# A change to a kernel

A Trainium2 kernel in Tile. Each change is traced through the code before it is run; then its result is given, and at the end why.

## The inputs

From the reference program:

~~~python
D_MODEL = 1024
BATCH = 1
SEQ = 512
DEPTH = 1
N_META = 16
BLOCK = 128
MLA_HEADS = 8
QK_NOPE = 64
QK_ROPE = 32
V_HEAD = 64
Q_LORA = 256
KV_LORA = 128
ROPE_THETA = 10000.0
MLA_WIDTH = MLA_HEADS * V_HEAD
CONV_CH = 512
CONV_K = 31
CONV_WIDTH = CONV_CH
MIX_WIDTH = MLA_WIDTH + CONV_WIDTH
IN_COLS = 2 * CONV_CH + Q_LORA + KV_LORA + QK_ROPE
N_KEYS = 128
N_EXPERTS = N_KEYS * N_KEYS
PEER_HEADS = 8
PEER_DK = 128
PEER_DK_HALF = PEER_DK // 2
PEER_TOPK = 16
PEER_CHUNK = 128
NORM_EPS = 1e-6
N_HEADS = 16
HEAD_DIM = 64
ATTN_WIDTH = N_HEADS * HEAD_DIM
KV_LATENT = 128
IDX_HEADS = 8
IDX_DIM = 64
TOPK_MAX = 256
Q_BLOCK = 128
RNN_WIDTH = 1024
RNN_BLOCKS = 16
RNN_BLOCK_DIM = RNN_WIDTH // RNN_BLOCKS
CONV_WIDTH_2 = 4
LRU_C = 8.0
SPLITS = (ATTN_WIDTH, KV_LATENT, IDX_HEADS * IDX_DIM, IDX_DIM, IDX_HEADS, ATTN_WIDTH, RNN_WIDTH, RNN_WIDTH, 2 * D_MODEL)
IN_WIDTH = sum(SPLITS)
_drawn_inputs = setup_inputs
def setup_inputs(seed=0):
    out = dict(first_inputs(seed))
    for name, value in second_inputs(seed + 1).items():
        if name != "x":
            out[name + "_2"] = value
    return out
def setup_inputs(seed=0):
    import zlib
    import numpy as np
    out = dict(_drawn_inputs(seed))
    spreads = {}
    factors = {'g_q': 3.404,
     'g_conv_ln': 2.803,
     'b_conv_ln': 3.157,
     'g_out_attn': 3.22,
     'g_out_conv': 3.092,
     'g_ffn_norm': 5.393,
     'norm_gain_2': 3.874,
     'b_merge_2': 28.15,
     'kv_norm_gain_2': 8.0,
     'idx_ln_gain_2': 5.772,
     'idx_ln_bias_2': 6.702,
     'conv_b_2': 7.345,
     'b_rg_a_2': 64.0,
     'b_rg_x_2': 64.0,
     'final_norm_gain_2': 31.141}
    for name, (base, spread) in spreads.items():
        noise = np.random.default_rng([zlib.crc32(name.encode()), seed]).standard_normal(out[name].shape)
        drawn = base * np.exp(spread * noise) if base else spread * noise
        out[name] = __import__('jax').numpy.asarray(drawn.astype(out[name].dtype))
    for name, factor in factors.items():
        out[name] = (out[name] * factor).astype(out[name].dtype)
    return out
~~~

## The kernel

This version passes the check below. Parts that the changes do not touch are left out, as marked.

~~~python
from contextlib import ExitStack
import numpy as np
import concourse.bass as bass
import concourse.tile as tile
from concourse import mybir
from concourse._compat import with_exitstack
F32 = mybir.dt.float32
F32R = mybir.dt.float32r
BF16 = mybir.dt.bfloat16
I32 = mybir.dt.int32
U32 = mybir.dt.uint32
AF = mybir.ActivationFunctionType
# ... lines 13 to 15 left out
D = 1024
KC = 8
S = 512
NT = 4
NM = 16
T = NM + S
EPS = 1e-6
NEG = -1.0e30
H1 = 8
H2 = 16
CONV_K = 31
ND = 3
TD = 128 * ND
# ... lines 29 to 35 stand in the diff
MOVED_SET = {(c, k) for c in (3,) for k in range(CONV_K)}
FIRST = (0, 1)
AFTER = {0: (2,), 2: (3,)}
SPREAD = (16, 16, 16, 16)
VECS = (("g_q", 2), ("g_kv", 1), ("conv_w", 4 * CONV_K), ("conv_b", 4), ("g_conv_ln", 4), ("b_conv_ln", 4),
# ... lines 41 to 46 left out
class Val:
    def __init__(self, ring=None, t=None):
        self.ring, self.t, self.slot, self.left, self.end, self.gives = ring, t, None, 0, 0.0, ()
class Ring:
    def __init__(self, tiles, hold=0):
        self.tiles, self.hold = tiles, hold
        self.free = [(0.0, k) for k in range(len(tiles))]
    def __call__(self):
        return Val(self)
class Order:
# ... lines 57 to 59 left out
    def op(self, eng, dur, fn, r=(), w=(), dma=None, bias=0):
        k = len(self.ops)
        opts = [(eng, dur)] if isinstance(eng, str) else list(zip(eng, dur))
        deps, vals = set(), []
        for x in r:
            deps.add(self.writer.get(x))
            self.readers.setdefault(x, []).append(k)
        for x in w:
            deps.add(self.writer.get(x))
            deps.update(self.readers.get(x, ()))
            self.writer[x] = k
            self.readers[x] = []
        deps -= {None, k}
        for x in list(r) + list(w):
            v = x[0] if isinstance(x, tuple) else x
            if v not in vals:
                vals.append(v)
                v.left += 1
        for d in deps:
            self.ops[d]["users"].append(k)
        self.ops.append(dict(n=k + bias, opts=opts, fn=fn, deps=deps, vals=vals, users=[], dma=dma))
    def run(self):
        ops, free, dma, order = self.ops, {}, 0.0, []
# ... lines 83 to 90 left out
        while ready:
# ... lines 92 to 119 left out
            if o["dma"]:
                dma = max(dma, o["t"] + 1.0) + o["dma"]
# ... lines 122 to 143 left out
def hybrid_mla_conv_peer_then_sparse_mla_rglru_kernel(ctx: ExitStack, tc: tile.TileContext, A, out, dbg=None):
    nc = tc.nc
    PE, DVE, ACT, POOL = nc.tensor, nc.vector, nc.scalar, nc.gpsimd
# ... lines 147 to 149 left out
    const = ctx.enter_context(tc.tile_pool(name="const", bufs=1, reuse_waits="tile"))
    dr = ctx.enter_context(tc.tile_pool(name="dr", bufs=1, space=bass.MemoryType.DRAM))
    sm = ctx.enter_context(tc.tile_pool(name="sm", bufs=8, reuse_waits="tile"))
    pss = {}
    def bank(name="ps"):
        return pss["ps"].tile([128, 512], F32, tag="ps", name=name)
# ... lines 156 to 158 left out
    POOL.iota(ii, pattern=[[1, 128]], base=0, channel_multiplier=-1)
    ident = const.tile([128, 128], F32, name="ident")
    DVE.tensor_scalar(ident, ii, 0.0, None, op0=ALU.is_equal)
# ... lines 162 to 164 left out
    DVE.tensor_scalar(cmask, ii, 0.0, NEG, op0=ALU.is_gt, op1=ALU.mult)
    onef = const.tile([128, 128], F32, name="onef")
    DVE.memset(onef, 1.0)
    mhalf = const.tile([128, 8], F32, name="mhalf")
    DVE.memset(mhalf, -0.5)
    vecs = const.tile([128, VEC_COLS], F32, name="vecs")
    junk = const.tile([128, 1024], BF16, name="junk")
# ... lines 172 to 181 left out
    def both(p, *idx):
        return (p[0][idx], p[1][idx])
    def rsqrt(dst, ss, scale, P=128):
# ... lines 185 to 188 left out
    def row_rstd(src, n, P=128):
# ... lines 190 to 197 left out
    def t_act(n):
        return 0.06 + n / 1200
    def t_dve(n, fast=1):
        return (n / fast + 62) / 960
# ... lines 202 to 208 left out
    class Phase(Order):
        def __init__(self, banks, psum):
            super().__init__(tc)
            self.bank = Ring([psum.tile([128, 512], F32, name=f"bank{k}") for k in range(banks)])
            self.raw, self.hi, self.lo = [Ring(x) for x in w_tiles]
        def load(self, dst, ap, src, nbytes, w=None, r=()):
            self.op("SP", 0.5, lambda e: nc.sync.dma_start(ap(), src), w=[w or dst], r=r, dma=nbytes / 360e3)
        def split(self, hi, lo, src, f, n, r, w, scale=None, flex=True, bias=0):
            def h(e):
                a, _, c = f()
# ... lines 219 to 230 left out
        def weights(self, src, cols=1024):
            raw, hi, lo = self.raw(), self.hi(), self.lo()
            self.load(raw, lambda: raw.t[:, :cols], src, 512 * cols)
            self.split(hi, lo, raw, lambda: (hi.t[:, :cols], lo.t[:, :cols], raw.t[:, :cols]), cols, [raw], [hi, lo])
            return hi, lo
        def mm(self, out, bank, n, l, r, start, stop, deps):
            self.op("PE", 3 * t_mm(n), lambda e: mm3(out(), l(), r(), start, stop), r=deps, w=[bank])
# ... lines 238 to 247 left out
        def project(self, src, x, bank=None):
            w = self.weights(src)
            bank = bank or self.bank()
# ... lines 251 to 257 left out
    keep = krt.enter_context(tc.tile_pool(name="keep", bufs=1, side="right", reuse_waits="tile"))
    xk = [keep.tile([128, KC, T], F32R, name=f"xk{k}") for k in range(2)]
    hres = dr.tile([128, NT, D], F32, name="hres")
    xgd = dr.tile([128, D], F32, name="xgd")
# ... lines 262 to 266 left out
    def first_half(P, j, x, deps, r_a):
        w, bk, a = P.weights(A["peer_ut"][j]), P.bank(), r_a()
        for c in range(KC):
            P.mm(lambda: bk.t[:, :TD], bk, TD, lambda c=c: both((w[0].t, w[1].t), slice(None), slice(128 * c, 128 * c + 128)),
                 lambda c=c: both(x(), slice(None), c, slice(0, TD)), c == 0, c == KC - 1, list(w) + deps(c))
        P.op("ACT", t_act(TD), lambda e: ACT.activation(a.t[:, :TD], bk.t[:, :TD], AF.Gelu), r=[bk], w=[a])
        return a
# ... lines 274 to 276 left out
    with ExitStack() as b1:
        pb = b1.enter_context(tc.tile_pool(name="pb", bufs=1, reuse_waits="tile"))
        pz = b1.enter_context(tc.tile_pool(name="ps1", bufs=1, space=PSUM, reuse_waits="tile"))
        P = Phase(6, pz)
        def ring(name, shape, dt, n):
            return Ring([pb.tile(shape, dt, name=f"{name}{k}") for k in range(n)])
# ... lines 283 to 286 left out
        r_f = Ring([d[:, k] for d in dbl for k in range(2)])
        r_f.free = [(0.0, k) for k in range(12, 20)]
# ... lines 289 to 291 left out
        r_st = ring("st", [128, 8], F32, 16)
# ... lines 293 to 307 left out
        def rstd(st, a, b, scale, n=128, k=1):
            P.op("DVE", 0.08, lambda e: DVE.tensor_scalar(st.t[:n, b:b + k], st.t[:n, a:a + k], scale, EPS, op0=ALU.mult,
                                                          op1=ALU.add), r=[(st, a)], w=[(st, b)])
            P.op("Pool", 0.5, lambda e: POOL.tensor_tensor(st.t[:n, b:b + k], st.t[:n, b:b + k], mhalf[:n, :k], op=ALU.pow),
                 w=[(st, b)])
        xs = [wide(k) for k in range(4)] + [wide(5)]
        gm = wide(4)
        X = r_x()
# ... lines 316 to 319 left out
        def wm_load(c2):
            raw = P.raw()
# ... lines 322 to 325 left out
        def load_x(i):
            n, _ = rows_of(i)
# ... lines 328 to 341 left out
        P.op("DVE", 0.2, lambda e: DVE.tensor_scalar(cw, vec("conv_w"), 0.5, None, op0=ALU.mult), r=[vV], w=[vcw])
# ... lines 343 to 347 left out
            P.op("DVE", t_dve(D), lambda e: DVE.scalar_tensor_tensor(x.t[:n], x.t[:n], st.t[:n, 1:2], gm.t[:n], op0=ALU.mult,
                                                                     op1=ALU.mult), r=[(st, 1), gm], w=[x])
# ... lines 350 to 352 left out
        def latents(i):
            (n, c0), b, st, cn, kt, t1, bt = rows_of(i), P.bank(), r_st(), r_f(), r_kt(), r_t1(), P.bank()
            for c in range(KC):
                P.mm(lambda: b.t[:n, :416], b, 416, lambda c=c: both(X.t, slice(None), c, slice(c0, c0 + n)),
                     lambda c=c: [wm[k][c // 4].t[:, 416 * (c % 4):416 * (c % 4) + 416] for k in range(2)],
                     c == 0, c == KC - 1, cols_of(X, c, [i]) + [(wm[k][c // 4], c // 2) for k in range(2)])
            if i < NT:
                P.op("ACT", t_act(256) + 0.1, lambda e: ACT.activation(cn.t[:, :256], b.t[:, :256], AF.Square,
                                                                       accum_out=st.t[:, 0:1]), r=[b], w=[(cn, 0), (st, 0)])
                rstd(st, 0, 2, 1.0 / 256)
                P.op("DVE", t_dve(256), lambda e: DVE.tensor_scalar(cn.t[:, :256], b.t[:, :256], st.t[:, 2:3], None,
                                                                    op0=ALU.mult), r=[b, (st, 2)], w=[(cn, 0)])
            P.op("ACT", t_act(128) + 0.1, lambda e: ACT.activation(cn.t[:n, 256:384], b.t[:n, 256:384], AF.Square,
                                                                   accum_out=st.t[:n, 1:2]), r=[b], w=[(cn, 1), (st, 1)])
            rstd(st, 1, 3, 1.0 / 128, n)
            P.op("DVE", t_dve(128), lambda e: DVE.tensor_scalar(cn.t[:n, 256:384], b.t[:n, 256:384], st.t[:n, 3:4], None,
                                                                op0=ALU.mult), r=[b, (st, 3)], w=[(cn, 1)])
            for q in range(2):
                P.op("DVE", t_dve(32), lambda e, q=q: DVE.tensor_tensor(
                    t1.t[:n, q], b.t[:n, 384:416].rearrange("p (a b) -> p a b", a=2),
                    cst[:n, i, None, 16 * q:16 * q + 16].to_broadcast([n, 2, 16]), op=ALU.mult), r=[b, vcst], w=[(t1, q)])
            for q in range(2):
                P.op("DVE", t_dve(32), lambda e, q=q: DVE.tensor_tensor(
                    kt.t[:n, 2:4, 16 * q:16 * q + 16], t1.t[:n, 0, q, None, :].to_broadcast([n, 2, 16]),
                    t1.t[:n, 1, 1 - q, None, :].to_broadcast([n, 2, 16]), op=ALU.add if q else ALU.subtract),
                    r=[(t1, 0), (t1, 1)], w=[kt])
            def turn_all(e):
                if i < NT:
                    for c in range(2):
                        PE.transpose(bt.t[:, 128 * c:128 * c + 128], cn.t[:, 128 * c:128 * c + 128], ident)
                PE.transpose(bt.t[:, 256:256 + n], cn.t[:n, 256:384], ident[:n, :n])
                PE.transpose(bt.t[:, 384:384 + n], kt.t[:n].rearrange("p a b -> p (a b)"), ident[:n, :n])
            P.op("PE", 0.44, turn_all, r=[(cn, 0), (cn, 1), kt], w=[bt])
            o = slice(c0, c0 + n)
            P.split(None, None, None, lambda: (CK[0].t[:, o], CK[1].t[:, o], bt.t[:, 256:256 + n]), n, [bt, vV],
                    [(CK[0], i), (CK[1], i)], scale=vec("g_kv"))
            P.split(None, None, None, lambda: (r_kT.tiles[0][0][64:, o], r_kT.tiles[0][1][64:, o], bt.t[64:, 384:384 + n]), n,
                    [bt], [(vkr, 0, i), (vkr, 1, i)], flex=False)
            if i < NT:
                oq = slice(128 * i, 128 * i + 128)
                for c in range(2):
                    P.split(None, None, None, lambda c=c: (CQ[c][0].t[:, oq], CQ[c][1].t[:, oq], bt.t[:, 128 * c:128 * c + 128]),
                            n, [bt, vV], [(CQ[c][0], i), (CQ[c][1], i)], scale=vec("g_q", c))
# ... lines 396 to 413 left out
                P.op("DVE", t_dve(264), lambda e, th=th, ba=ba, hf=hf: DVE.scalar_tensor_tensor(
                    hb[m].t[:, 14 + 264 * hf:278 + 264 * hf], th.t[:, :264], 1.0, ba.t[:, :264], op0=ALU.add, op1=ALU.mult),
                    r=[th, ba], w=[(hb[m], hf)])
# ... lines 417 to 421 left out
                P.op("DVE", t_dve(S), lambda e: DVE.tensor_scalar(a.t[:, :S], src(), w1, vec("conv_b", c), op0=ALU.mult,
                                                                  op1=ALU.add), r=r, w=[a], bias=bias)
# ... lines 424 to 426 left out
                P.op("Pool", t_pool(S), lambda e: POOL.tensor_add(a.t[:, :S], a.t[:, :S], t.t[:, :S]), r=[t], w=[a], bias=bias)
            else:
                P.op("DVE", t_dve(S), lambda e: DVE.scalar_tensor_tensor(a.t[:, :S], src(), w1, a.t[:, :S], op0=ALU.mult,
                                                                         op1=ALU.add), r=r, w=[a], bias=bias)
# ... lines 431 to 441 left out
        def head(hd, wq, v, ob):
# ... lines 443 to 448 left out
            P.op("DVE", t_dve(S), lambda e: DVE.tensor_mul(qf.t[:, :S], b.t, ropeq), r=[b, vrope], w=[qf])
# ... lines 450 to 457 left out
            def tile_of(i):
                n, Pt, d, bt = NM + 128 * (i + 1), r_f(), r_st(), P.bank()
# ... lines 460 to 476 left out
                P.op("DVE", t_dve(n), lambda e: DVE.tensor_reduce(d.t[:, 0:1], view(), op=ALU.max,
                                                                  axis=AX.XY if i == NT - 1 else AX.X, negate=True),
                     r=[sp], w=[(d, 0)])
                P.op("ACT", t_act(n) + 0.2, lambda e: ACT.activation(pv_(), view(), AF.Exp, bias=d.t[:, 0:1],
                                                                     accum_out=d.t[:, 1:2]), r=[sp, (d, 0)], w=[Pt, (d, 1)])
                P.op("DVE", 0.08, lambda e: DVE.reciprocal(d.t[:, 2:3], d.t[:, 1:2]), r=[(d, 1)], w=[(d, 2)])
                P.op(["Pool", "DVE"], [0.14 + n / 960, t_dve(n, 2) + 0.4], lambda e: ENG[e].tensor_scalar(
                    Pt.t[:, NM:n], Pt.t[:, NM:n], d.t[:, 2:3], 1.0, op0=ALU.mult, op1=ALU.mult), r=[(d, 2)], w=[Pt])
                P.op(["Pool", "DVE"], [0.16, t_dve(16, 2) + 0.2], lambda e: ENG[e].tensor_scalar(
                    pm[:, i, hd, :], Pt.t[:, :NM], d.t[:, 2:3], 1.0, op0=ALU.mult, op1=ALU.mult), r=[(d, 2), Pt], w=[(vpm, hd, i)])
# ... lines 487 to 513 left out
            P.op("Pool", 2.0, lambda e, k=k: POOL.tensor_copy(r_kT.tiles[1][k][64:], f32(r_kT.tiles[0][k][64:])),
                 r=[(vkr, k, i) for i in range(NT + 1)], w=[(vkr, k, "2")])
# ... lines 516 to 533 left out
            P.op("DVE", t_dve(128), lambda e, k=k: DVE.tensor_copy(
                REP[k].t[:, :128].rearrange("p (a b) -> p a b", a=H1), f32(CK[k].t[:, None, :NM]).to_broadcast([128, H1, NM])),
                r=[(CK[k], NT)], w=[REP[k]])
# ... lines 537 to 539 left out
        P.op("DVE", t_dve(S), lambda e: DVE.tensor_mul(hm.t[:, :S], hm.t[:, :S], bm_.t), r=[bm_], w=[hm])
# ... lines 541 to 551 left out
            P.op("DVE", t_dve(S), lambda e, at=at, bo=bo: DVE.tensor_add(at.t[:, :S], at.t[:, :S], bo.t), r=[bo], w=[at])
# ... lines 553 to 565 left out
            P.op("DVE", 0.08, lambda e: DVE.tensor_scalar(st.t[:, :4], bk.t[:, 0:8:2], scale, EPS, op0=ALU.mult, op1=ALU.add),
                 r=[bk], w=[st])
            P.op("Pool", 0.5, lambda e: POOL.tensor_tensor(st.t[:, :4], st.t[:, :4], mhalf[:, :4], op=ALU.pow), w=[st])
            return st
        def conv_norm():
# ... lines 571 to 575 left out
                P.op("DVE", t_dve(S), lambda e, a=a: DVE.scalar_tensor_tensor(a.t[:, :S], bk.t, -1.0 / 512, a.t[:, :S],
                                                                              op0=ALU.mult, op1=ALU.add), r=[bk], w=[a])
# ... lines 578 to 593 left out
            half = rstd4(sums(acc), 1.0 / 2048)
# ... lines 595 to 631 left out
        vhr, vxg = Val(t=hres), Val(t=xgd)
# ... lines 633 to 652 left out
        def scores_of(m, kw):
# ... lines 654 to 661 left out
            def pair_of_tiles(i2):
                b2, t, u = P.bank(), r_f(), r_f()
                for i in (i2, i2 + 1):
                    P.mm(lambda i=i: b2.t[:, 256 * (i - i2):256 * (i - i2) + 256], b2, 256,
                         lambda i=i: [x.t[:, 128 * i:128 * i + 128] for x in q],
                         lambda: both((kw[0].t, kw[1].t), slice(None), slice(256 * (m % 4), 256 * (m % 4) + 256)),
                         i == i2, i > i2, list(kw) + q)
                P.op("ACT", t_act(S), lambda e: ACT.copy(t.t[:, :S], b2.t), r=[b2], w=[t])
                four = [(sv[:, i2 + k // 2, m, k % 2], si[:, i2 + k // 2, m, k % 2], slice(128 * k, 128 * k + 128)) for k in range(4)]
# ... lines 671 to 683 left out
        for m in range(H1):
            if m % 4 == 0:
                kw = P.weights(A["peer_keys"][m // 4])
            scores_of(m, kw)
        for j in range(JC):
            ahead(P, j, lambda: XP.t, lambda c: cols_of(XP, c, range(ND)), r_f)
        if dbg is not None:
            for i in range(NT):
                for hf in range(2):
                    P.op("SP", 1.0, lambda e, i=i, hf=hf: nc.sync.dma_start(
                        dbg["h1"][:, i, 512 * hf:512 * hf + 512], hh[i][hf].t[:, :S]), r=[hh[i][hf]])
        P.run()
    NB = TD // 32
    gd = dr.tile([NB, 128, 128 * 32], F32, name="gd")
    xres = dr.tile([128, NT, D], F32, name="xres")
    kst = ExitStack()
    keep2 = kst.enter_context(tc.tile_pool(name="keep2", bufs=1, side="right", reuse_waits="tile"))
# ... lines 701 to 706 stand in the diff
    with ExitStack() as rt:
        pr = rt.enter_context(tc.tile_pool(name="pr", bufs=1, reuse_waits="tile"))
        pz = rt.enter_context(tc.tile_pool(name="ps2", bufs=1, space=PSUM, reuse_waits="tile"))
        P = Phase(8, pz)
        def ring(name, shape, dt, n):
            return Ring([pr.tile(shape, dt, name=f"{name}{k}") for k in range(n)])
        r_a, r_s, r_u = ring("a", [128, TD], F32, 3), ring("s", [128, 256], F32, 10), ring("u", [128, 128], U32, 3)
        r_c, r_c1, r_st = ring("c", [128, H1, 16, 16], F32, 3), ring("c1", [128, 4, 256], F32, 1), ring("st", [128, 8], F32, 4)
        r_g, r_o = ring("g", [128, 5, 128], F32, 2), ring("o", [128, 4, 128], F32, 10)
        r_sp = ring("sp", [128, 128, 32], F32, 2)
        i16 = pr.tile([128, 16], F32, name="i16")
        POOL.iota(i16, pattern=[[1, 16]], base=0, channel_multiplier=0, allow_small_or_imprecise_dtypes=True)
        iof = pr.tile([128, 128], F32, name="iof")
        POOL.iota(iof, pattern=[[1, 128]], base=0, channel_multiplier=0, allow_small_or_imprecise_dtypes=True)
        vgd = Val(t=gd)
# ... lines 722 to 725 left out
        def route(i):
# ... lines 727 to 729 left out
            P.op(LO, t_big, lambda e: ENG[e].tensor_tensor(
                cand.t, svi[:, :, 0, :, None].to_broadcast(big), svi[:, :, 1, None, :].to_broadcast(big), op=ALU.add), w=[cand])
# ... lines 732 to 745 left out
            st = r_st()
# ... lines 747 to 775 left out
        def dense_gates(i, srcs):
            bt, gt = P.bank(), r_g()
# ... lines 778 to 781 left out
            P.op("ACT", t_act(384), lambda e: ACT.copy(gt.t[:, :3].rearrange("p a b -> p (a b)"), bt.t[:, :384]), r=[bt], w=[gt])
            P.op("DVE", t_dve(256), lambda e: DVE.tensor_scalar(gt.t[:, 3:5].rearrange("p a b -> p (a b)"), bt.t[:, 128:384], -1.0, None,
                                                                op0=ALU.mult), r=[bt], w=[(gt, "n")])
            for blk in range(4):
# ... lines 786 to 788 left out
                P.op("SP", 0.5, lambda e, sp=sp, blk=blk: nc.sync.dma_start(gd[4 * i + blk], sp.t.rearrange("p a b -> p (a b)")),
                     r=[(sp, q) for q in range(8)], w=[(vgd, i, blk)], dma=5.8)
        def group(i, blk, q, gt, sp):
            oa, ob, bk, t0 = r_o(), r_o(), P.bank(), 32 * blk + 4 * q
            t4 = slice(t0, t0 + 4)
# ... lines 794 to 807 left out
            P.op("ACT", t_act(S), lambda e: ACT.copy(sp.t[:, :, 4 * q:4 * q + 4].rearrange("p j t -> p t j"),
                                                     bk.t.rearrange("p (t j) -> p t j", t=4)), r=[bk], w=[(sp, q)])
        js = iter(range(JC, J0))
        def some(n):
            for _ in range(n):
                j = next(js, None)
                if j is not None:
                    ahead(P, j, lambda: xk, lambda c: [], r_a)
        per = -(-(J0 - JC) // 7)
        for i in range(ND):
            srcs = route(i)
            some(per)
            dense_gates(i, srcs)
            some(per)
# ... lines 822 to 856 stand in the diff
            P.split(None, None, None, lambda: (cT[0][:, o], cT[1][:, o], bt.t[:, :128]), 128, [(bt, 0)],
                    [(vc, 0, i), (vc, 1, i)], scale=vec("kv_norm_gain_2"))
            P.op("DVE", t_dve(128), lambda e: DVE.tensor_scalar(kf.t, bt.t[:, 128:256], vec("idx_ln_gain_2"), vec("idx_ln_bias_2"),
                                                                op0=ALU.mult, op1=ALU.add), r=[(bt, 1)], w=[kf])
            P.split(None, None, None, lambda: (kiT[0][:, o], kiT[1][:, o], kf.t), 128, [kf], [(vk, 0, i), (vk, 1, i)])
        return latents, (vc, vk, vw)
# ... lines 863 to 869 left out
    DVE.tensor_scalar(tl[3], tl[1], 1.0, -1.0, op0=ALU.add, op1=ALU.add)
# ... lines 871 to 882 left out
    with ExitStack() as mn:
        pm_ = mn.enter_context(tc.tile_pool(name="pe", bufs=1, reuse_waits="tile"))
        pz = mn.enter_context(tc.tile_pool(name="ps3", bufs=1, space=PSUM, reuse_waits="tile"))
        P = Phase(2, pz)
        def ring(name, shape, dt, n):
            return Ring([pm_.tile(shape, dt, name=f"{name}{k}") for k in range(n)])
        yb = [[pz.tile([128, 512], F32, name=f"y{i}{hf}") for hf in range(2)] for i in range(ND)]
        vy = [[Val(t=x) for x in y] for y in yb]
        for i in range(ND):
            for hf in range(2):
                P.bank.tiles.append(yb[i][hf])
# ... lines 894 to 901 stand in the diff
        r_wh, r_wl = ring("wh_", [128, TD], F32R, 3), ring("wl_", [128, TD], F32R, 3)
        r_tab, r_j, r_st = ring("tab", [128, 2, D], F32, TABS), ring("j", [128, D], BF16, 1), ring("st", [128, 4], F32, 6)
        items, nxt, q = [], 0, 0.0
        for j in range(J0, 128):
            items.append((j, True))
# ... lines 907 to 910 left out
                q -= 1
        items += [(j, False) for j in range(nxt, J0)]
        NI = len(items)
        vp_, vwo = Val(t=items), Val(t=items)
# ... lines 915 to 920 stand in the diff
                       NB * JG * 32 * 512)
# ... lines 922 to 930 stand in the diff
            P.load(vr, lambda: vr.t, A["peer_vj"][j], 1 << 19)
            P.split(None, None, None, lambda: (vh.t, vl.t, vr.t), D, [vr], [vh, vl])
            P.op("DVE", t_dve(TD), lambda e: DVE.tensor_mul(w.t.rearrange("p (b t) -> p b t", t=32),
                                                            a.t.rearrange("p (b t) -> p b t", t=32), t.t[:, :, j % JG]),
                 r=[a, t], w=[w, vwo])
            P.split(None, None, None, lambda: (wh.t, wl.t, w.t), TD, [w], [wh, wl])
            def second_half(i):
                def f(e):
                    o = slice(128 * i, 128 * i + 128)
# ... lines 940 to 945 left out
        def fetch(k, n):
            tab, st, j = r_tab(), r_st(), r_j()
            P.op("Pool", 1.04, lambda e: POOL.indirect_dma_start(
                out=tab.t.rearrange("p a d -> p (a d)"), out_offset=None, in_=A["peer_tab"],
                in_offset=bass.IndirectOffsetOnAxis(ap=eidx[:, k:k + 1], axis=0)),
                r=[(vp_, n)] if n >= 0 else [], w=[tab], dma=2.92)
            P.op("DVE", t_dve(D), lambda e: DVE.scalar_tensor_tensor(j.t, tab.t[:, 0], 1.0, xg, op0=ALU.mult, op1=ALU.mult,
                                                                     accum_out=st.t[:, 0:1]), r=[tab, vxg], w=[j, (st, 0)])
            P.op("ACT", 0.2, lambda e: ACT.activation(st.t[:, 1:2], st.t[:, 0:1], AF.Gelu), r=[(st, 0)], w=[(st, 1)])
            P.op("DVE", 0.07, lambda e: DVE.tensor_mul(st.t[:, 2:3], st.t[:, 1:2], gates_g[:, k:k + 1]), r=[(st, 1)], w=[(st, 2)])
            P.op("DVE", t_dve(D), lambda e: DVE.scalar_tensor_tensor(hg, tab.t[:, 1], st.t[:, 2:3], hg, op0=ALU.mult, op1=ALU.add),
                 r=[(st, 2), tab], w=[vhg])
        cost = [2.0 if f else 1.0 for _, f in items]
        done, k = 0.0, 0
# ... lines 960 to 965 stand in the diff
            else:
                late.append(second)
            done += cost[n]
            while k < min(128, done / sum(cost) * GRATE * 128):
                fetch(k, n - GLAG)
                k += 1
        assert k == 128
        X = Val(t=xk)
        gn = r_tab()
# ... lines 975 to 981 stand in the diff
                x, vx = (lambda: hg), vhg
            else:
                x, vx = (lambda: xu.t[:, 0]), (xu, 0)
                P.load(vx, x, hres[:, i], 1 << 19, r=[(vp_, NI - 6)])
# ... lines 986 to 989 left out
            P.op(LO, [t_dve(D), t_pool(D)], lambda e: ENG[e].tensor_mul(u(), x(), gn.t[:, 0]), r=[vx, (gn, 0)], w=[(xu, 1)])
            P.op("ACT", t_act(D) + 0.1, lambda e: ACT.activation(junk, x(), AF.Square, accum_out=st.t[:, 0:1]), r=[vx], w=[(st, 0)])
            P.op("ACT", t_act(D) + 0.1, lambda e: ACT.activation(junk, u(), AF.Square, accum_out=st.t[:, 1:2]), r=[(xu, 1)],
                 w=[(st, 1)])
            P.op("DVE", 0.08, lambda e: DVE.tensor_scalar(st.t[:, 2:3], st.t[:, 0:1], EPS / D, EPS * EPS, op0=ALU.mult, op1=ALU.add),
                 r=[(st, 0)], w=[(st, 2)])
            P.op("DVE", 0.08, lambda e: DVE.scalar_tensor_tensor(st.t[:, 3:4], st.t[:, 1:2], 1.0 / D, st.t[:, 2:3], op0=ALU.mult,
                                                                 op1=ALU.add), r=[(st, 1), (st, 2)], w=[(st, 3)])
            P.op("Pool", 0.5, lambda e: POOL.tensor_tensor(st.t[:, 3:4], st.t[:, 3:4], mhalf[:, :1], op=ALU.pow), w=[(st, 3)])
            P.op("DVE", 0.08, lambda e: DVE.tensor_scalar(st.t[:, 4:5], st.t[:, 0:1], 1.0 / D, EPS, op0=ALU.mult, op1=ALU.add),
                 r=[(st, 0)], w=[(st, 4)])
            P.op("Pool", 0.5, lambda e: POOL.tensor_tensor(st.t[:, 4:5], st.t[:, 4:5], mhalf[:, :1], op=ALU.pow), w=[(st, 4)])
            P.op("DVE", t_dve(D), lambda e: DVE.scalar_tensor_tensor(t.t, u(), st.t[:, 3:4], gn.t[:, 1], op0=ALU.mult, op1=ALU.mult),
                 r=[(xu, 1), (st, 3), (gn, 1)], w=[t])
            P.turned(X, lambda c: t.t[:, 128 * c:128 * c + 128], [[t], [t]], 128, 128 * i, i)
            P.op("Pool", 0.14 + D / 960, lambda e: POOL.tensor_scalar(xu.t[:, 0], u(), st.t[:, 4:5], 1.0, op0=ALU.mult, op1=ALU.mult),
                 r=[(xu, 1), (st, 4)], w=[(xu, 0)], bias=300)
# ... lines 1007 to 1019 stand in the diff
        q1 = b2.enter_context(tc.tile_pool(name="q1", bufs=1, reuse_waits="tile"))
        f_tiles = [q1.tile([128, S], F32, name=f"q{k}") for k in range(FS)]
        qst = ExitStack()
        q2 = qst.enter_context(tc.tile_pool(name="q2", bufs=1, reuse_waits="tile"))
        ps_pool = qst.enter_context(tc.tile_pool(name="ps4", bufs=1, space=PSUM, reuse_waits="tile"))
        P = Phase(8, ps_pool)
        P.NEAR = NEAR2
        P.bank.hold = BHOLD
        def ring(name, shape, dt, n):
            return Ring([q2.tile(shape, dt, name=f"{name}{k}") for k in range(n)])
        bias2 = q2.tile([128, NT, S], F32, name="bias2")
# ... lines 1031 to 1037 stand in the diff
        for x in r_v.tiles:
            POOL.memset(f32(x[:, :, :, 64:128]), 0.0)
        def pinned(n):
            v = [r_f() for _ in range(n)]
            for x in v:
# ... lines 1043 to 1052 stand in the diff
            n, r0, bk, rl, s_ = 128 * (i + 1), 64 * (j % 2), P.bank(), r_f(), sidx[i - 1]
            P.mm(lambda: bk.t[:, :n], bk, n,
                 lambda: (q.t[r0:r0 + 64, 0, n - 128:n], q.t[r0:r0 + 64, 1, n - 128:n]),
                 lambda: (kiT[0][r0:r0 + 64, :n], kiT[1][r0:r0 + 64, :n]), True, True, [(q, 0), (q, 1)] + k_last)
            P.op("ACT", t_act(n), lambda e: ACT.activation(rl.t[:, :n], bk.t[:, :n], AF.Relu), r=[bk], w=[rl])
            if j == 0:
                P.op("DVE", t_dve(n, 2), lambda e: DVE.tensor_scalar(s_.t[:, :n], rl.t[:, :n], widx[:, i, 0:1], 0.0,
                                                                     op0=ALU.mult, op1=ALU.add), r=[rl, (vw, i)], w=[s_])
            else:
                P.op("DVE", t_dve(n), lambda e: DVE.scalar_tensor_tensor(s_.t[:, :n], rl.t[:, :n], widx[:, i, j:j + 1],
                                                                         s_.t[:, :n], op0=ALU.mult, op1=ALU.add),
                     r=[rl, (vw, i)], w=[s_])
        def index(m):
            bk, q = P.project(A["w_in_2"][8 + m], xc_), r_q()
# ... lines 1067 to 1070 left out
        def choose(i):
            n, v = 128 * (i + 1), sidx[i - 1]
            P.op("DVE", t_dve(128), lambda e: DVE.tensor_add(v.t[:, n - 128:n], v.t[:, n - 128:n], cmask), w=[v], bias=CHOOSE)
            for k in range(16):
                m8 = r_st()
# ... lines 1076 to 1083 left out
        def part_weights(src):
            raw, g = P.raw(), r_g()
            P.load(raw, lambda: raw.t[:, :256], src, 131072)
            P.split(None, None, None, lambda: (g.t[:, 0], g.t[:, 1], raw.t[:, :256]), 256, [raw], [(g, 0), (g, 1)])
            return g
        def rnn_in(m):
            b, xc, xs, g = P.project(A["w_in_2"][20 + m], xc_), r_f(), r_q(), part_weights(A["w_rg"][m])
            w4 = [cw2[:, 4 * m + q:4 * m + q + 1] for q in range(4)]
            P.op("DVE", t_dve(S), lambda e: DVE.tensor_scalar(xc.t, b.t, w4[3], cb2[:, m:m + 1], op0=ALU.mult,
# ... lines 1093 to 1134 left out
        def head(hd, q, kk, v, PT, ob):
# ... lines 1136 to 1138 left out
            def tile_of(i):
                n, b, L, d, bt = 128 * (i + 1), P.bank(), r_f(), r_st(), P.bank()
# ... lines 1141 to 1146 left out
                P.op("ACT", t_act(n) + 0.2, lambda e: ACT.activation(L.t[:, :n], L.t[:, :n], AF.Exp, scale=-1.0, bias=d.t[:, 0:1],
                                                                     accum_out=d.t[:, 1:2]), r=[(d, 0)], w=[L, (d, 1)])
# ... lines 1149 to 1210 left out
        with ExitStack() as s4:
            po = s4.enter_context(tc.tile_pool(name="po", bufs=1, reuse_waits="tile"))
            ps_pool = s4.enter_context(tc.tile_pool(name="pso", bufs=1, space=PSUM, reuse_waits="tile"))
            P = Phase(8, ps_pool)
            def ring(name, shape, dt, n):
                return Ring([po.tile(shape, dt, name=f"{name}{k}") for k in range(n)])
            r_f = Ring(f_tiles)
            taken = {v.slot for v in hs + of}
            r_f.free = [(0.0, k) for k in range(FS) if k not in taken]
            def kept(vs):
                out_ = [Val(t=v.t) for v in vs]
                for v, o in zip(vs, out_):
                    o.gives = [(r_f, v.slot)]
                return out_
            hs, of = kept(hs), kept(of)
            r_x, r_st = ring("x", [128, S], F32R, 31), ring("st", [128, 4], F32, 4)
            gout = po.tile([128, D], F32, name="gout")
            vgo, vxr = Val(t=gout), Val(t=xres)
# ... lines 1229 to 1233 left out
            def gated(w, x, gate, m):
                b, t, y = P.project(w, x), r_f(), r_f()
                bg = P.project(A["w_in_2"][gate], xc_)
                P.op("ACT", t_act(S) + 0.1, lambda e: ACT.activation(t.t, bg.t, AF.Tanh, scale=0.5, bias=hbm[:, m:m + 1]),
                     r=[bg], w=[t])
                P.op("DVE", t_dve(S), lambda e: DVE.scalar_tensor_tensor(y.t, t.t, 1.0, b.t, op0=ALU.add, op1=ALU.mult),
# ... lines 1240 to 1242 left out
            ms = [gated(A["w_rnn_proj_2"][m], hsx, 44 + m, 8 + m) for m in range(KC)]
            ofx = [parts(v) for v in of]
            mx = []
            def mix(m):
                y, r_ = gated(A["w_attn_proj_2"][m], ofx, 36 + m, m), ms[m]
                P.op(LO, [t_dve(S), t_pool(S)], lambda e: ENG[e].tensor_add(y.t, y.t, r_.t), r=[r_], w=[y])
                hi, lo = r_x(), r_x()
                P.split(None, None, None, lambda: (hi.t, lo.t, y.t), S, [y], [hi, lo], scale=0.5)
                mx.append((hi, lo))
# ... lines 1252 to 1285 stand in the diff
    K, M = w.shape
    return w.reshape(K // 128, 128, M // 128, 128).transpose(2, 1, 0, 3).reshape(M // 128, 128, K)
def _cols(v):
    return v.reshape(-1, 128).T
def _rows(v):
# ... lines 1291 to 1293 left out
def _layout(inp):
# ... lines 1295 to 1315 left out
    o["vecs"] = np.concatenate([v[n] if n in v else _cols(a[n][0]) for n, _ in VECS], 1)
# ... lines 1317 to 1373 left out
~~~

## The check

Each version is built for the chip and then run in the instruction-level simulator with its race detector on. The run must end, and the outputs must be finite and agree with the reference within bounds. A version can fail by a data race, a semaphore race, a deadlock, NaN or inf, wrong values, a read of memory that it has not written, or a refusal by the build. The simulator fills memory that was never written with NaN and refuses most reads of bytes that still belong to an earlier tile. Tile gives a tile its slot at its first write; tiles of one tag take their slots in the order in which the code first writes them, while other ready work may be reordered; a deadlock over slots is found when the kernel is built. The race detector takes semaphore waits and drains, with what follows from them, as order. Queue order serves between TensorE's matmuls and transposes, except in the row-tile case below; on another engine it does not order a compute instruction's write after an earlier compute instruction's read, whatever the distance. It also counts as data races, when nothing orders them, two engines on one PSUM bank and 32-partition quadrant, reads included; two matmuls from different row tiles of one tiling mode into one bank and quadrant; and two Pool instructions in which different Q7 cores both read or both write the same 16 partitions, the cores being counted from each operand's start partition. A wait on an engine's compute instruction covers its earlier compute instructions. Most reads of SBUF or PSUM bytes last written under another tensor's name are refused, padding included.

## Change 1, to the kernel above

~~~diff
--- before.py
+++ after.py
@@ -29,7 +29,7 @@
 JG = 4
 J0, JC = 52, 6
 CHOOSE = -400
-FS, QS, VS, NEAR2, BHOLD, FHOLD, POOLB = 27, 5, 1, 60, 0, 4, 0.4
+FS, QS, VS, NEAR2, BHOLD, FHOLD, POOLB = 26, 5, 1, 60, 0, 4, 0.4
 RNN_FIRST = ((0, 1, 2, 3),)
 RNN_AFTER = {0: (4, 5, 6, 7)}
 LATE, TABS, GRATE, GLAG = 3, 3, 1.03, 4
@@ -701,6 +701,7 @@
     cT = [keep2.tile([128, S], F32R, name=f"cT{k}") for k in range(2)]
     kiT = [keep2.tile([128, S], F32R, name=f"kiT{k}") for k in range(2)]
     widx = keep2.tile([128, NT, 8], F32, name="widx")
+    zs = keep2.tile([128, NT, 200], F32, name="zs")
     gates_g = pp.tile([128, 128], F32, name="gates_g")
     eidx = pp.tile([128, 128], I32, name="eidx")
     vgg, vei = Val(t=gates_g), Val(t=eidx)
@@ -822,35 +823,41 @@
         route(ND)
         some(J0)
         P.run()
-    def latents_of(P, ring, r_s2, X):
-        vc, vk, vw = Val(t=cT), Val(t=kiT), Val(t=widx)
-        r_cn, r_kf = ring("cn", [128, 384], F32, 1), ring("kf", [128, 128], F32, 1)
+    vz = Val(t=zs)
+    def small_of(P, X):
         ws = [P.weights(A["w_small"][q], 800) for q in range(2)]
-        def latents(i):
-            b, st, cn, kf, bt = P.bank(), r_s2(), r_cn(), r_kf(), P.bank()
-            o = slice(128 * i, 128 * i + 128)
+        def small(i):
+            b, o = P.bank(), slice(128 * i, 128 * i + 128)
             for c in range(KC):
                 P.mm(lambda: b.t[:, :200], b, 200, lambda c=c: both(xk, slice(None), c, o),
                      lambda c=c: [x.t[:, 200 * (c % 4):200 * (c % 4) + 200] for x in ws[c // 4]], c == 0, c == KC - 1,
                      list(ws[c // 4]) + cols_of(X, c, [i]))
+            P.op("ACT", t_act(200), lambda e: ACT.copy(zs[:, i], b.t[:, :200]), r=[b], w=[(vz, i)])
+        return small
+    def latents_of(P, ring, r_s2):
+        vc, vk, vw = Val(t=cT), Val(t=kiT), Val(t=widx)
+        r_cn, r_kf = ring("cn", [128, 384], F32, 2), ring("kf", [128, 128], F32, 1)
+        def latents(i):
+            b, st, cn, kf, bt = Val(t=zs[:, i]), r_s2(), r_cn(), r_kf(), P.bank()
+            o = slice(128 * i, 128 * i + 128)
             P.op("DVE", t_dve(8), lambda e: DVE.tensor_scalar(widx[:, i], b.t[:, 192:200], float(8 ** -0.5), 0.125,
-                                                              op0=ALU.mult, op1=ALU.mult), r=[b], w=[(vw, i)])
+                                                              op0=ALU.mult, op1=ALU.mult), r=[(vz, i)], w=[(vw, i)])
             P.op("ACT", t_act(128) + 0.1, lambda e: ACT.activation(cn.t[:, 256:384], b.t[:, :128], AF.Square,
-                                                                   accum_out=st.t[:, 0:1]), r=[b], w=[(cn, 2), (st, 0)])
+                                                                   accum_out=st.t[:, 0:1]), r=[(vz, i)], w=[(cn, 2), (st, 0)])
             P.op("DVE", t_dve(1), lambda e: DVE.tensor_scalar(st.t[:, 1:2], st.t[:, 0:1], 1.0 / 128, EPS,
                                                               op0=ALU.mult, op1=ALU.add), r=[(st, 0)], w=[(st, 1)])
-            P.op("DVE", t_dve(64), lambda e: DVE.bn_stats(st.t[:, 4:10], b.t[:, 128:192]), r=[b], w=[(st, 4)])
+            P.op("DVE", t_dve(64), lambda e: DVE.bn_stats(st.t[:, 4:10], b.t[:, 128:192]), r=[(vz, i)], w=[(st, 4)])
             P.op("DVE", t_dve(6), lambda e: DVE.bn_aggr(st.t[:, 10:12], st.t[:, 4:10]), r=[(st, 4)], w=[(st, 10)])
             P.op("DVE", t_dve(1), lambda e: DVE.tensor_scalar(st.t[:, 2:3], st.t[:, 11:12], EPS, None, op0=ALU.add),
                  r=[(st, 10)], w=[(st, 2)])
             P.op("Pool", 0.6, lambda e: POOL.tensor_tensor(st.t[:, 12:14], st.t[:, 1:3], mhalf[:, :2], op=ALU.pow),
                  r=[(st, 1), (st, 2)], w=[(st, 12)])
             P.op("DVE", t_dve(128), lambda e: DVE.tensor_scalar(cn.t[:, :128], b.t[:, :128], st.t[:, 12:13], None,
-                                                                op0=ALU.mult), r=[b, (st, 12)], w=[(cn, 0)])
+                                                                op0=ALU.mult), r=[(vz, i), (st, 12)], w=[(cn, 0)])
             for d in range(2):
                 P.op("DVE", t_dve(64), lambda e, d=d: DVE.tensor_scalar(
                     cn.t[:, 128 + 64 * d:192 + 64 * d], b.t[:, 128:192], st.t[:, 10:11], st.t[:, 13:14],
-                    op0=ALU.subtract, op1=ALU.mult), r=[b, (st, 10), (st, 12)], w=[(cn, 1)])
+                    op0=ALU.subtract, op1=ALU.mult), r=[(vz, i), (st, 10), (st, 12)], w=[(cn, 1)])
             for d in range(2):
                 P.op("PE", 0.11, lambda e, d=d: PE.transpose(bt.t[:, 128 * d:128 * d + 128], cn.t[:, 128 * d:128 * d + 128],
                                                              ident), r=[(cn, d)], w=[(bt, d)])
@@ -894,8 +901,6 @@
                 vy[i][hf].gives = [(P.bank, len(P.bank.tiles) - 1)]
         hg, xg = pm_.tile([128, D], F32, name="hg"), pm_.tile([128, D], F32, name="xg")
         vhg, vxg, vxr = Val(t=hg), Val(t=xg), Val(t=xres)
-        P.load(vxg, lambda: xg, xgd, 1 << 19)
-        P.load(vhg, lambda: hg, hres[:, ND], 1 << 19)
         r_vr, r_vh, r_vl = ring("vr", [128, D], F32, 2), ring("vh", [128, D], F32R, 3), ring("vl", [128, D], F32R, 3)
         r_gt = {f: ring("gt" + f, [128, NB, JG, 32], F32, 2) for f in "fa"}
         r_a, r_al, r_w = ring("a", [128, TD], F32, 3), ring("al", [128, TD], F32, 3), ring("w", [128, TD], F32, 2)
@@ -915,6 +920,8 @@
         GT = {}
         def item(n):
             j, full = items[n]
+            if full:
+                a = first_half(P, j, lambda: xk, lambda c: [], r_a)
             if j % JG == 0:
                 t = r_gt["f" if full else "a"]()
                 P.load(t, lambda: t.t.rearrange("p b j t -> p b (j t)"), gd[:, :, 32 * j:32 * (j + JG)].rearrange("b i x -> i b x"),
@@ -922,9 +929,7 @@
                 for k in range(JG):
                     GT[j + k] = t
             t = GT[j]
-            if full:
-                a = first_half(P, j, lambda: xk, lambda c: [], r_a)
-            else:
+            if not full:
                 a = r_al()
                 P.load(a, lambda: a.t, actd[j], TD * 512)
             vr, vh, vl, w, wh, wl = r_vr(), r_vh(), r_vl(), r_w(), r_wh(), r_wl()
@@ -960,6 +965,9 @@
         late = []
         for n in range(NI):
             second = item(n)
+            if n == 0:
+                P.load(vxg, lambda: xg, xgd, 1 << 19)
+                P.load(vhg, lambda: hg, hres[:, ND], 1 << 19)
             if n < NI - LATE:
                 for i in range(ND):
                     second(i)
@@ -975,7 +983,7 @@
         for q, name in enumerate(("g_final", "norm_gain_2")):
             P.load((gn, q), lambda q=q: gn.t[:, q], A[name], 1 << 19, r=[(vp_, NI - 8)])
         r_s2 = ring("s2", [128, 16], F32, 8)
-        latents, _ = latents_of(P, ring, r_s2, X)
+        small = small_of(P, X)
         def stream(i):
             xu, t, st = r_tab(), r_t(), r_s2()
             if i == ND:
@@ -1007,13 +1015,12 @@
             P.op("SP", 0.5, lambda e: nc.sync.dma_start(xres[:, i], xu.t[:, 0]), r=[(xu, 0)], w=[(vxr, i)], dma=1.5, bias=300)
         r_t = r_vr
         stream(ND)
-        latents(ND)
+        small(ND)
         for i in range(ND):
             for second in late:
                 second(i)
             stream(i)
-            if i < ND - 1:
-                latents(i)
+            small(i)
         P.run()
     est.close()
     with ExitStack() as b2:
@@ -1031,7 +1038,7 @@
         dump("xT2", xk[0][:, :, :S].bitcast(F32))
         vx, vb = Val(t=xk), Val(t=bias2)
         xc_ = [(lambda c=c: xk[0][:, c, :S], lambda c=c: xk[1][:, c, :S], [vx]) for c in range(KC)]
-        r_f, r_q, r_g = Ring(f_tiles), ring("q2", [128, 2, S], F32R, QS), ring("g2", [128, 2, 256], F32R, 3)
+        r_f, r_q, r_g = Ring(f_tiles), ring("q2", [128, 2, S], F32R, QS), ring("g2", [128, 2, 256], F32R, 2)
         r_f.hold = FHOLD
         r_v, r_PT = ring("v2", [128, 2, NT, 192], F32R, VS), ring("PT", [128, 2, 1664], F32R, 2)
         r_st = ring("st", [128, 16], F32, 16)
@@ -1043,10 +1050,11 @@
                 x.left = 1
             return v
         hs, of = pinned(KC), pinned(KC)
-        latents, (vc, vk, vw) = latents_of(P, ring, r_st, Val(t=xk))
-        latents(ND - 1)
-        k_last = [(vk, k, ND - 1) for k in range(2)]
-        c_last = [(vc, k, ND - 1) for k in range(2)]
+        latents, (vc, vk, vw) = latents_of(P, ring, r_st)
+        for i in (3, 0, 1, 2):
+            latents(i)
+        k_last = [(vk, k, i) for k in range(2) for i in range(NT)]
+        c_last = [(vc, k, i) for k in range(2) for i in range(NT)]
         P.load(vb, lambda: bias2, A["dist"], 1 << 20)
         sidx = [r_f() for _ in range(1, NT)]
         def index_head(q, j, i):
@@ -1252,34 +1260,44 @@
             for m in range(KC):
                 mix(m)
             P.load(vgo, lambda: gout, A["final_norm_gain_2"], 1 << 19, r=[mx[0][0]])
-            def finish(i, bs):
-                x, st = P.raw(), r_st()
-                P.load(x, lambda: x.t, xres[:, i], 1 << 19)
-                for hf in range(2):
-                    P.op("DVE", t_dve(S), lambda e, hf=hf: DVE.tensor_add(
-                        x.t[:, 512 * hf:512 * hf + 512], x.t[:, 512 * hf:512 * hf + 512], bs[hf].t), r=[bs[hf]], w=[x])
-                P.op("ACT", t_act(D) + 0.2, lambda e: ACT.activation(junk, x.t, AF.Square, accum_out=st.t[:, 0:1]),
-                     r=[x], w=[(st, 0)])
-                P.op("DVE", 0.08, lambda e: DVE.tensor_scalar(st.t[:, 1:2], st.t[:, 0:1], 1.0 / D, EPS, op0=ALU.mult, op1=ALU.add),
-                     r=[(st, 0)], w=[(st, 1)])
-                P.op("Pool", 0.5, lambda e: POOL.tensor_tensor(st.t[:, 2:3], st.t[:, 1:2], mhalf[:, :1], op=ALU.pow),
-                     r=[(st, 1)], w=[(st, 2)])
-                P.op("DVE", t_dve(D), lambda e: DVE.scalar_tensor_tensor(x.t, x.t, st.t[:, 2:3], gout, op0=ALU.mult, op1=ALU.mult),
-                     r=[(st, 2), vgo], w=[x])
-                P.op("SP", 0.5, lambda e: nc.sync.dma_start(out[128 * i:128 * i + 128, :], x.t), r=[x], dma=1.4)
-            bs = [[P.bank() for _ in range(2)] for _ in range(NT)]
+            xo, so = [[r_f(), r_f()] for _ in range(NT)], [r_st() for _ in range(NT)]
+            def out_half(i, half, b):
+                x, st, o = xo[i][half], so[i], slice(512 * half, 512 * half + 512)
+                P.load(x, lambda: x.t, xres[:, i, o], 1 << 18, r=[mx[0][0]])
+                P.op("DVE", t_dve(S), lambda e: DVE.tensor_add(x.t, x.t, b.t), r=[b], w=[x])
+                P.op("ACT", t_act(S) + 0.2, lambda e: ACT.activation(junk[:, :S], x.t, AF.Square, accum_out=st.t[:, half:half + 1]),
+                     r=[x], w=[(st, half)])
+            def finish(i):
+                st = so[i]
+                P.op("DVE", 0.08, lambda e: DVE.tensor_scalar(st.t[:, 2:3], st.t[:, 0:1], st.t[:, 1:2], 1.0 / D, op0=ALU.add,
+                                                              op1=ALU.mult), r=[(st, 0), (st, 1)], w=[(st, 2)])
+                P.op("DVE", 0.08, lambda e: DVE.tensor_scalar(st.t[:, 2:3], st.t[:, 2:3], EPS, None, op0=ALU.add), w=[(st, 2)])
+                P.op("Pool", 0.5, lambda e: POOL.tensor_tensor(st.t[:, 3:4], st.t[:, 2:3], mhalf[:, :1], op=ALU.pow),
+                     r=[(st, 2)], w=[(st, 3)])
+                for half in range(2):
+                    x, o = xo[i][half], slice(512 * half, 512 * half + 512)
+                    P.op("DVE", t_dve(S), lambda e, x=x, o=o: DVE.scalar_tensor_tensor(
+                        x.t, x.t, st.t[:, 3:4], gout[:, o], op0=ALU.mult, op1=ALU.mult), r=[(st, 3), vgo], w=[x])
+                    P.op("SP", 0.5, lambda e, x=x, o=o: nc.sync.dma_start(out[128 * i:128 * i + 128, o], x.t), r=[x], dma=0.7)
             for half in range(2):
-                for c2 in range(4):
-                    w = P.weights(A["w_out_2"][half, c2])
-                    for cc in range(2):
-                        c = 2 * c2 + cc
+                bs = [P.bank() for _ in range(NT)]
+                def run_half(half, bs):
+                    def product(w, c, i):
+                        P.mm(lambda: bs[i].t, bs[i], S,
+                             lambda: both((mx[c][0].t, mx[c][1].t), slice(None), slice(128 * i, 128 * i + 128)),
+                             lambda: both((w[0].t, w[1].t), slice(None), slice(512 * (c % 2), 512 * (c % 2) + 512)),
+                             c == 0, c == KC - 1, list(w) + list(mx[c]))
+                    w4 = [P.weights(A["w_out_2"][half, c2]) for c2 in range(4)]
+                    for c in range(4):
                         for i in range(NT):
-                            P.mm(lambda i=i, half=half: bs[i][half].t, bs[i][half], S,
-                                 lambda c=c, i=i: both((mx[c][0].t, mx[c][1].t), slice(None), slice(128 * i, 128 * i + 128)),
-                                 lambda w=w, cc=cc: both((w[0].t, w[1].t), slice(None), slice(512 * cc, 512 * cc + 512)),
-                                 c == 0, c == KC - 1, list(w) + list(mx[c]))
-            for i in range(NT):
-                finish(i, bs[i])
+                            product(w4[c // 2], c, i)
+                    for i in range(NT):
+                        for c in range(4, KC):
+                            product(w4[c // 2], c, i)
+                        out_half(i, half, bs[i])
+                        if half:
+                            finish(i)
+                run_half(half, bs)
             P.run()
     krt.close()
 def _chunks(w):
~~~

### Trace

1. Hunks in order.
 - `FS` 27 to 26: one fewer `[128, S]` F32 tile in `q1`.
 - New tile `zs` `[128, 4, 200]` F32 in `keep2`.
 - `latents_of` splits into `small_of` (matmuls into a bank, ACT copy to `zs`) and `latents_of` (reads `zs`); `cn` ring 1 to 2.
 - Loads of `xg` and `hg` move behind `item(0)`.
 - `first_half` moves ahead of the gate-table load in `item`.
 - Phase three calls `small` for 3, 0, 1, 2.
 - `g2` ring 3 to 2.
 - Phase four runs `latents` for 3, 0, 1, 2; `k_last` and `c_last` cover all i.
 - The final phase holds output halves in `r_f` slots, takes four banks per half, and writes `out` in halves.

2. Space, per partition. `zs` is 4*200*4 = 3200 bytes. Phase three loses `cn` and `kf` (1536 + 512), so it grows by 1152. Phase four: +3200, +1536 for the second `cn`, -2048 for the f tile, -2048 for `g2`, so +640. The last phase: -2048 for the f tile. The routing phase gains 3200, if `keep2` stands open there as printed. No total can be formed because many tiles are left out. Growth is small.

3. `zs` contents: who writes, who reads? `small(i)` does `ACT.copy(zs[:, i], b.t[:, :200])` after a K loop of 8 that starts at c = 0 and stops at c = 7 on its own bank. The calls are `small(ND)` and then `small(i)` for i = 0, 1, 2, so all four rows are written under the name `zs`. The old `if i < ND - 1` guard has gone, so row 2 is included. Reads cover columns 0:128, 128:192 and 192:200, all inside 200. ScalarE may read PSUM and write SBUF.

4. Phase crossing. `vz` is made once, while each `Phase` is a new Order whose writer map is presumably fresh (its constructor is left out). In phase four `(vz, i)` then has no writer in that Order. That costs only scheduling knowledge: `P.run()` for phase three has already emitted the copies, and Tile adds semaphores from tile accesses. `b = Val(t=zs[:, i])` appears in no `r` or `w` list; every reading op lists `(vz, i)` instead. `keep2` outlives the start of phase four, since `cT` and `kiT` from it are written there.

5. Could `stream(i)` overwrite `xk` while a `first_half` still needs it? `first_half` passes empty deps, so Order itself sees no conflict. Columns 384:512 are written by `stream(3)`; `first_half` reads `slice(0, TD)`, which is 0:384, disjoint. For i = 0, 1, 2 the visible call order has each `late` second half for i ahead of `stream(i)`; how its residual input consumes the bank is left out (986 to 989). This ordering is not altered by the change: `small(i)` only reads, listing `cols_of(X, c, [i])` after the turn.

6. Can phase four read `widx`, `kiT` or `cT` too early? The four calls write `(vw, i)`, `(vk, k, i)` and `(vc, k, i)` for i = 3, 0, 1, 2. `index_head` reads `widx[:, i, j]` with `(vw, i)`, and `kiT[...][:n]` with `k_last`, now all eight keys. With the old lists, rows 0, 1 and 3 would have been missing here; the new comprehension closes that. `c_last` likewise has eight keys; its users are left out.

7. Operands of `latents`. DVE now takes SBUF inputs where it took PSUM: `tensor_scalar` and `bn_stats` on `zs`, all starting at partition 0, with scalars from `st` at partition 0 too. No quadrant mismatch arises. `cn` slots 0 and 1 alternate; the transposes carry `(cn, d)`. `bt` is the only bank taken.

8. Moved loads. `item(0)` does not name `xg` or `hg`. The `n == 0` loads come before the `while k <` loop in the same trip, so the first `fetch` finds writers for `vxg` and `vhg`. The last use, `x = hg` in `stream(ND)`, is far behind. The `item` change assigns `a` in exactly one branch before `r=[a, t]`; `GT[j]` is still filled at `j % JG == 0` before it is read.

9. `r_f` in phase four: 26 slots, 16 pinned, 3 for `sidx`, leaving 7 where there were 8. The slot code in `run` that applies `FHOLD = 4` is left out, so whether some head needs eight at once cannot be shown. A head tile takes one `L` and `index_head` one `rl`; nothing printed needs eight together. `g2` at 2 gives one `g` per printed `rnn_in`, so two suffice for progress.

10. `r_f` in the final phase. Free at start: 26 - 16 = 10; `kept` returns the other 16 as values are converted. The eight `xo` loads wait on `mx[0][0]`. That needs mix 0, whose projection reads all of `ofx`, so the `of` slots are back, and `ms[0]` similarly needs all of `hsx`. At that moment up to 8 `ms` values and 8 `xo` stand, 16 of 26. The ten left serve `t` and `y`; each gated product holds two banks of eight until `y` is written, so four in flight need at most eight. Suspicion of slot starvation finds no cycle.

11. Banks and weights. `bs` is four per half, eight in all, as before. Half 0: c = 0..3 uses `w4[0]`, `w4[1]` over i = 0..3; then for i = 0, c = 4..7 with `w4[2]`, `w4[3]`, then `out_half(0, 0, bs[0])`. Each bank gets c = 0 first and c = 7 last, one group per bank, so clearing bits harms no other group. `product` binds w, c, i per call, `run_half` binds `bs`, so no late binding. `w4[0]` frees after c = 1, so a short weight ring delays but does not cycle.

12. Arithmetic at the end. `(st0 + st1) * (1/D)`, then `+ EPS`, then `pow` with `mhalf` on Pool: mean square to the power -0.5, as before. Column 3 exists in `[128, 4]`; four `st` values meet ring 4. `finish(i)` runs only when `half` is 1, after both sums are issued; deps `(st, 0)` and `(st, 1)` bind them. The second op lists only `w=[(st, 2)]`, but `op` adds the previous writer for `w`. The scale op writes `x`, after the Square read, through the readers list. `junk[:, :S]` is written by ACT alone.

13. DRAM. `xres[:, i, o]` is `[128, 512]`, 262144 bytes = `1 << 18`, matching `x.t`. Each half writes disjoint columns of `out`. `xres` was written in phase three, with Tile tracking the tile.

14. Weighing. No data fault was found. Residual doubts are space in the routing phase and the one slot fewer in phase four, both hidden in left-out lines. The riskiest new access is the phase-four read of `zs` rows; `small(i)` in the unguarded loop, after `small(ND)`, closes it. Forecast: the version should pass.

Verdict before the run: it passes the check (chance of passing: 84 in 100).

### Result

The version passed the check.

## Why change 1 passed

A near version read memory that it had not written, or went out of bounds:

~~~text
RuntimeError: Attempt to read data for sbuf tensor xg_6145 (id: 141) accessed memory that's potentially conflicting with
  - r3_118 (line 282, id: 30)
  - a2_3418 (line 713, id: 94)
  - s0_3419 (line 713, id: 95)
  - s1_3420 (line 713, id: 96)
~~~

From that version to this one:

~~~diff
--- before.py
+++ after.py
@@ -966,5 +966,5 @@
         for n in range(NI):
             second = item(n)
-            if n == 1:
+            if n == 0:
                 P.load(vxg, lambda: xg, xgd, 1 << 19)
                 P.load(vhg, lambda: hg, hres[:, ND], 1 << 19)
~~~

The fragile place is the move of the `xg` and `hg` loads out of the phase's opening into `for n in range(NI)`. `fetch` reads `xg` in its first DVE op, and its third and last DVE op reads and rewrites `hg`.

Trip 0 already fetches. The first item is `(J0, True)`, so `done` is 2.0 and `k = 0` satisfies `k < min(128, done / sum(cost) * GRATE * 128)`. If all 52 activations below `J0` are items, `sum(cost)` is 204, the bound is about 1.29, and trip 0 issues two fetches. `if n == 0:` stands above that loop, so `self.writer` knows `vxg` and `vhg` before any reader is listed.

The near version has `if n == 1:`. Its trip-0 fetches are recorded with no writer for `xg`, so nothing holds them behind the load. The message says so: a read of `xg_6145` meets bytes of `a2`, `s0` and `s1`, which match the routing phase's `ring("a", ...)` and `ring("s", ...)`, and of `r3`. The reading instruction is not named; likely it is `fetch`'s `scalar_tensor_tensor`.

The deciding rule, that most reads of bytes still belonging to an earlier tile are refused, is the checker's, as the message shows here. The `writer` bookkeeping is in the code. The unchanged kernel was protected by loading both tiles before the loop.

On a chip. No chip run of this version is shown, and a pass in the simulator leaves that open.

The trace in hindsight. The forecast was right. Step 8 decided it: the loads "come before the `while k <` loop in the same trip", the very order the near version breaks, though it ran no numbers for trip 0. Step 14 ranked the `zs` rows as riskiest; the near run points to `xg`.

Step 10 is false at "each gated product holds two banks of eight until `y` is written". The printed use of `bg` ends with the Tanh that writes `t`; the `y` op reads `t.t` and `b.t`, so only `b`'s bank is held until then, and the cap of four in flight does not follow.

The pass settles the open space and slot doubts of steps 2, 9 and 10 for build and simulator. Steps 4, 5, 9 and 11 leaned on left-out lines.

To carry over. When a load moves into a loop, run the first trip by hand and check that the load is recorded above every reader that trip can issue, including readers behind a progress counter that is already positive.
